# Depthwise convolution taps on VectorE: two running sums with a relaxed same-engine wait, and a new spread of taps over the projection phases

A Trainium2 kernel in raw Bass, reviewed for correctness before it was run.

## The reference

~~~python
import jax, jax.numpy as jnp
from jax import lax
import numpy as np
D_MODEL = 2048
BATCH = 1
SEQ = 512
DEPTH = 1
D_CONV = D_MODEL // 2
CONV_WIDTH = 31
D_POOL = D_MODEL // 2
POOL_WINDOWS = (2, 4, 8, 16)
N_POOL_GROUPS = len(POOL_WINDOWS)
POOL_GROUP_DIM = D_POOL // N_POOL_GROUPS
N_BRANCHES = 2
D_IN_PROJ = 2 * D_CONV + D_POOL + N_BRANCHES * D_MODEL
D_FF = 5632
FFN_CONV_WIDTH = 3
PLE_DIM = 256
EPS = 1e-6
kernel_name = "hybrid_conformer_pool_gated_block"
def rmsnorm(x, g):
    xf = x.astype(jnp.float32)
    y = xf * lax.rsqrt(jnp.mean(xf * xf, axis=-1, keepdims=True) + EPS) * g.astype(jnp.float32)
    return y.astype(x.dtype)
def layernorm(x, g, b):
    xf = x.astype(jnp.float32)
    mu = jnp.mean(xf, axis=-1, keepdims=True)
    var = jnp.mean(jnp.square(xf - mu), axis=-1, keepdims=True)
    y = (xf - mu) * lax.rsqrt(var + EPS) * g.astype(jnp.float32) + b.astype(jnp.float32)
    return y.astype(x.dtype)
def causal_depthwise_conv(u, w, b):
    k, c = w.shape
    y = lax.conv_general_dilated(
        u, w[:, None, :].astype(u.dtype),
        window_strides=(1,), padding=[(k - 1, 0)],
        dimension_numbers=("NWC", "WIO", "NWC"),
        feature_group_count=c)
    return y + b.astype(u.dtype)
def causal_pool_minus_self(u, window):
    uf = u.astype(jnp.float32)
    seq = uf.shape[1]
    cs = jnp.cumsum(uf, axis=1)
    shifted = jnp.pad(cs[:, :-window], ((0, 0), (window, 0), (0, 0)))
    count = jnp.minimum(jnp.arange(seq, dtype=jnp.float32) + 1.0, float(window))
    mean = (cs - shifted) / count[None, :, None]
    return (mean - uf).astype(u.dtype)
def setup_inputs(seed: int = 0) -> dict:
    key = jax.random.key(seed)
    ks = jax.random.split(key, 32)
    nrm = lambda k, shape, scale: jax.random.normal(k, shape, jnp.float32) * scale
    gain = lambda k, n: 1.0 + 0.01 * jax.random.normal(k, (n,), jnp.float32)
    return {
        "x": nrm(ks[0], (BATCH, SEQ, D_MODEL), 1.0),
        "p": nrm(ks[1], (DEPTH, BATCH, SEQ, PLE_DIM), 1.0),
        "mix_pre_g": gain(ks[2], D_MODEL),
        "w_in": nrm(ks[3], (D_MODEL, D_IN_PROJ), D_MODEL ** -0.5),
        "conv_a_w": nrm(ks[4], (CONV_WIDTH, D_CONV), CONV_WIDTH ** -0.5),
        "conv_a_b": nrm(ks[5], (D_CONV,), 0.01),
        "ln_a_g": gain(ks[6], D_CONV),
        "ln_a_b": nrm(ks[7], (D_CONV,), 0.01),
        "w_a_out": nrm(ks[8], (D_CONV, D_MODEL), D_CONV ** -0.5),
        "pool_w": nrm(ks[9], (N_POOL_GROUPS, POOL_GROUP_DIM, POOL_GROUP_DIM), POOL_GROUP_DIM ** -0.5),
        "pool_scale": 1.0 + 0.1 * jax.random.normal(ks[10], (D_POOL,), jnp.float32),
        "w_b_out": nrm(ks[11], (D_POOL, D_MODEL), D_POOL ** -0.5),
        "w_o": nrm(ks[12], (D_MODEL, D_MODEL), D_MODEL ** -0.5),
        "mix_post_g": gain(ks[13], D_MODEL),
        "ffn_pre_g": gain(ks[14], D_MODEL),
        "w_up": nrm(ks[15], (D_MODEL, 2 * D_FF), D_MODEL ** -0.5),
        "conv_f_w": nrm(ks[16], (FFN_CONV_WIDTH, 2 * D_FF), FFN_CONV_WIDTH ** -0.5),
        "conv_f_b": nrm(ks[17], (2 * D_FF,), 0.01),
        "w_down": nrm(ks[18], (D_FF, D_MODEL), D_FF ** -0.5),
        "ffn_post_g": gain(ks[19], D_MODEL),
        "w_ple": nrm(ks[20], (PLE_DIM, D_MODEL), PLE_DIM ** -0.5),
        "w_ple_gate": nrm(ks[21], (D_MODEL, D_MODEL), D_MODEL ** -0.5),
        "ple_post_g": gain(ks[22], D_MODEL),
    }
def reference(x, p, mix_pre_g, w_in, conv_a_w, conv_a_b, ln_a_g, ln_a_b, w_a_out,
              pool_w, pool_scale, w_b_out, w_o, mix_post_g, ffn_pre_g, w_up,
              conv_f_w, conv_f_b, w_down, ffn_post_g, w_ple, w_ple_gate, ple_post_g):
    bsz, seq, _ = x.shape
    for i in range(DEPTH):
        h = rmsnorm(x, mix_pre_g)
        proj = h @ w_in
        a_in, b_in, gates = jnp.split(proj, [2 * D_CONV, 2 * D_CONV + D_POOL], axis=-1)
        a_val, a_gate = jnp.split(a_in, 2, axis=-1)
        a = a_val * jax.nn.sigmoid(a_gate)
        a = causal_depthwise_conv(a, conv_a_w, conv_a_b)
        a = jax.nn.silu(layernorm(a, ln_a_g, ln_a_b))
        y_a = a @ w_a_out
        b_groups = b_in.reshape(bsz, seq, N_POOL_GROUPS, POOL_GROUP_DIM)
        pooled = jnp.stack(
            [causal_pool_minus_self(b_groups[:, :, g], w) for g, w in enumerate(POOL_WINDOWS)],
            axis=2)
        mixed = jnp.einsum("bsgc,gcd->bsgd", pooled, pool_w).reshape(bsz, seq, D_POOL)
        y_b = (mixed * pool_scale) @ w_b_out
        g_a, g_b = jnp.split(jax.nn.sigmoid(gates), N_BRANCHES, axis=-1)
        merged = g_a * y_a + g_b * y_b
        x = x + rmsnorm(merged @ w_o, mix_post_g)
        h2 = rmsnorm(x, ffn_pre_g)
        up = causal_depthwise_conv(h2 @ w_up, conv_f_w, conv_f_b)
        u_gate, u_val = jnp.split(up, 2, axis=-1)
        f = (jax.nn.gelu(u_gate, approximate=True) * u_val) @ w_down
        x = x + rmsnorm(f, ffn_post_g)
        e = (p[i] @ w_ple) * jax.nn.sigmoid(x @ w_ple_gate)
        x = x + rmsnorm(e, ple_post_g)
    return x
_drawn_inputs = setup_inputs
def setup_inputs(seed=0):
    import zlib
    import numpy as np
    out = dict(_drawn_inputs(seed))
    spreads = {}
    factors = {'mix_pre_g': 6.708,
     'conv_a_b': 23.226,
     'ln_a_g': 46.657,
     'ln_a_b': 49.544,
     'mix_post_g': 30.668,
     'ffn_pre_g': 36.441,
     'conv_f_b': 37.076,
     'ffn_post_g': 173.955,
     'ple_post_g': 200.0}
    for name, (base, spread) in spreads.items():
        noise = np.random.default_rng([zlib.crc32(name.encode()), seed]).standard_normal(out[name].shape)
        drawn = base * np.exp(spread * noise) if base else spread * noise
        out[name] = __import__('jax').numpy.asarray(drawn.astype(out[name].dtype))
    for name, factor in factors.items():
        out[name] = (out[name] * factor).astype(out[name].dtype)
    return out
~~~

## The kernel before

This version passed the check below.

Parts that the change does not touch are left out, as marked.

~~~python
from contextlib import ExitStack
import numpy as np
import concourse.bass as bass
from concourse import mybir
F32 = mybir.dt.float32
F32R = mybir.dt.float32r
ALU = mybir.AluOpType
ACT = mybir.ActivationFunctionType
P = 128
TOK = 512
BLK = TOK // P
D = 2048
DC = D // P
H = D // 2
HC = H // P
FF = 5632
FC = FF // P
CONV_W = 31
PAD = CONV_W - 1
WINDOWS = (2, 4, 8, 16)
PGD = H // len(WINDOWS)
PPAD = 16
FTAPS = 3
PLE = 256
PLEC = PLE // P
EPS = 1e-6
GRP = 4
NGRP = FC // GRP
UNIT = 8 * P
RAW, SLOTS, BANKS = 2, 4, 4
U_A = 0
U_B = U_A + 4 * HC
U_P = U_B + 2 * HC
U_M1 = U_P + 2
U_M2 = U_M1 + 3 * DC
U_O = U_M2 + 3 * DC
U_F = U_O + 2 * DC
U_L = U_F + 4 * FC + 8 * NGRP
U_G = U_L + 4
U_END = U_G + 2 * DC
T_A = DC
T_B = T_A + 2 * HC
T_P = T_B + HC
T_M1 = T_P + HC
T_M2 = T_M1 + 2 * DC
T_O = T_M2 + 2 * DC
T_F = T_O + DC
T_G = T_F + 2 * FC + DC * NGRP
Q_LN, Q_O, Q_X2, Q_F, Q_E = 0, HC, HC + DC, HC + 2 * DC, HC + 3 * DC
S_LN, S_X2, S_F, S_E = 0, HC, HC + DC, HC + 2 * DC
G_A, G_M1, G_M2, G_G = 0, HC, HC + DC, HC + 2 * DC
C_MIXPRE, C_MIXPOST, C_FFNPRE, C_FFNPOST, C_PLEPOST = 0, DC, 2 * DC, 3 * DC, 4 * DC
C_CAB = 5 * DC
C_LNG = C_CAB + HC
C_LNB = C_LNG + HC
C_PSC = C_LNB + HC
C_CAW = C_PSC + HC
C_CFB = C_CAW + CONV_W * HC
C_CFW = C_CFB + 2 * FC
C_ALL = C_CFW + FTAPS * 2 * FC
class At:
    def __init__(self, c, i=None, k=0):
        self.c, self.i, self.k = c, i, k
    def __add__(self, n):
        return At(self.c + n, self.i, self.k)
    def value(self):
        return self.c if self.i is None or self.k == 0 else self.i * self.k + self.c
    def slot(self, n):
        assert self.k % n == 0
        return self.c % n
    def raw_count(self):
        assert self.k % RAW == 0
        return At(16 * (self.c // RAW + 1), self.i, 16 * self.k // RAW)
class Tally:
    def __init__(self, eng, sem):
        self.eng, self.sem, self.at = eng, sem, At(0)
    def __call__(self, ins):
        ins.then_inc(self.sem, 1)
        self.at = self.at + 1
    def settle(self):
        self.eng.wait_ge(self.sem, self.at.value())
    def enter(self, i, per):
        self.base, self.at = self.at.c, At(self.at.c, i, per)
    def leave(self, n, per):
        assert self.at.c - self.base == per, f"the loop adds {self.at.c - self.base}, not {per}"
        self.at = At(self.base + n * per)
def build(nc, x, p, mix_pre_g, w_in, conv_a_w, conv_a_b, ln_a_g, ln_a_b, w_a_out, pool_w, pool_scale, w_b_out,
          w_o, mix_post_g, ffn_pre_g, w_up, conv_f_w, conv_f_b, w_down, ffn_post_g, w_ple, w_ple_gate,
          ple_post_g, out):
    xt_dram = nc.dram_tensor("xt_dram", (P, DC, TOK), F32, kind="Internal").ap()
    x2_dram = nc.dram_tensor("x2_dram", (P, DC, TOK), F32, kind="Internal").ap()
    ctx = ExitStack()
    with ctx:
        sem = lambda name: ctx.enter_context(nc.semaphore(name))
        cursor = [16512]
        def region(nbytes):
            at = cursor[0]
            cursor[0] += (nbytes + 63) // 64 * 64
            return at
        def place(name, shape, dt, offset):
            return nc.alloc_sbuf_tensor_at(name, shape, dt, offset=offset)
        FULL = DC * TOK * 4
        r_raw, r_whi, r_wlo = region(RAW * UNIT * 4), region(SLOTS * UNIT * 4), region(SLOTS * UNIT * 4)
        r1, r2, r3, r4 = region(FULL), region(FULL), region(FULL), region(FULL)
        r5 = region(HC * (PAD + TOK) * 4)
        w_raw = place("w_raw", [P, RAW, UNIT], F32, r_raw)
        w_hi = place("w_hi", [P, SLOTS, UNIT], F32R, r_whi)
        w_lo = place("w_lo", [P, SLOTS, UNIT], F32R, r_wlo)
        xg_hi = place("xg_hi", [P, DC, TOK], F32R, r1)
        xg_lo = place("xg_lo", [P, DC, TOK], F32R, r2)
        x2_back = place("x2_back", [P, DC, TOK], F32, r1)
        x3_hi = place("x3_hi", [P, DC, TOK], F32R, r2)
        y_nat = place("y_nat", [P, 2, BLK, TOK], F32, r2)
        xt = place("xt", [P, DC, TOK], F32, r3)
        pooled_hi = place("pooled_hi", [P, HC, TOK], F32R, r3)
        pooled_lo = place("pooled_lo", [P, HC, TOK], F32R, r3 + FULL // 2)
        merged = place("merged", [P, DC, TOK], F32, r3)
        x2 = place("x2", [P, DC, TOK], F32, r3)
        f_acc = place("f_acc", [P, DC, TOK], F32, r3)
        x3_lo = place("x3_lo", [P, DC, TOK], F32R, r3)
        x_nat = place("x_nat", [P, BLK, D], F32, r4)
        mixed_hi = place("mixed_hi", [P, HC, TOK], F32R, r4)
        mixed_lo = place("mixed_lo", [P, HC, TOK], F32R, r4 + FULL // 2)
        a_hi = place("a_hi", [P, HC, TOK], F32R, r4)
        a_lo = place("a_lo", [P, HC, TOK], F32R, r4 + FULL // 2)
        og = place("og", [P, DC, TOK], F32, r4)
# ... lines 127 to 133 left out
        pool_f = place("pool_f", [P, TOK], F32, r_pool + 12 * (PPAD + TOK))
        a_conv = place("a_conv", [P, HC, PAD + TOK], F32, r5)
        up_gate = place("up_gate", [P, 2 + TOK], F32, r5)
        up_val = place("up_val", [P, 2 + TOK], F32, r5 + 2112)
# ... lines 138 to 144 left out
        small = lambda name, shape: place(name, shape, F32, region(4 * int(np.prod(shape[1:]))))
        par = small("par", [P, C_ALL])
        ident = small("ident", [P, P])
        ones = small("ones", [P, P])
        diag = small("diag", [P, BLK, P])
        r_bc = small("r_bc", [P, TOK])
        sq = small("sq", [P, 2, TOK])
        acc = small("acc", [P, TOK])
        scaled = small("scaled", [P, TOK])
        sig = small("sig", [P, TOK])
        tmp = small("tmp", [P, TOK])
        conv_acc = small("conv_acc", [P, TOK])
        x_sums = small("x_sums", [P, 2 * BLK])
        x_sum = small("x_sum", [P, BLK])
# ... lines 159 to 163 left out
        ps = ctx.enter_context(nc.psum_tensor("ps", [P, 8, TOK], F32))
# ... lines 165 to 192 left out
        F_UP = lambda j: U_F if j == 0 else U_F + 4 * GRP + 24 * (j - 1)
        F_DOWN = lambda j: U_F + 4 * GRP + 24 * j + (4 * GRP if j < NGRP - 1 else 0)
        FT_UP = lambda j: T_F if j == 0 else T_F + 2 * GRP + 24 * (j - 1)
        FT_DOWN = lambda j: T_F + 2 * GRP + 24 * j + (2 * GRP if j < NGRP - 1 else 0)
        @block.sync
        def _(sp):
# ... lines 199 to 201 left out
            def load(u, src, width=P):
                if not (u.i is None and u.c < RAW):
                    sp.wait_ge(lo_ready, (u + (1 - RAW)).value())
                    sp.sem_inc(slots_freed, 1)
                s = u.slot(RAW)
                sp.dma_start(w_raw[:, s].rearrange("p (k n) -> p k n", n=width), src).then_inc(raw_in[s], 16)
            def column(u, w, col, halves=2):
                for h in range(halves):
                    load(u + h, w[:, 8 * h:8 * h + 8, bass.ds(col, P)])
            for h in range(2):
                for b in range(BLK):
# ... lines 213 to 229 left out
            def down(u, row, v):
                load(u, wdn[:, row:row + GRP, bass.ds(v, 2 * P)] if isinstance(row, int) else wdn[:, bass.ds(row, GRP), v:v + 2 * P], 2 * P)
            with sp.Fori(0, GRP) as c:
                column(At(F_UP(0), c, 4), wup, c * P)
# ... lines 234 to 279 left out
        def _(pe):
            pe.wait_ge(consts_ready, 2)
            def bank_free(t):
                if not (t.i is None and t.c < BANKS):
                    pe.wait_ge(tiles_taken, (t + (1 - BANKS)).value())
            def products(o, s, cols, hi, lo, start, stop):
                pe.matmul(o, w_hi[:, s, cols], hi, start=start, stop=False)
                pe.matmul(o, w_hi[:, s, cols], lo, start=False, stop=False)
                return pe.matmul(o, w_lo[:, s, cols], hi, start=False, stop=stop)
            def tile(u, t, hi, lo, chunks=DC, arrives=None):
                bank_free(t)
                for k in range(chunks):
                    if k % 8 == 0:
                        pe.wait_ge(lo_ready, (u + (k // 8 + 1)).value())
                    if arrives is not None:
                        pe.wait_ge(arrives, k + 1)
                    last = products(ps[:, t.slot(BANKS)], (u + k // 8).slot(SLOTS), slice(k % 8 * P, (k % 8 + 1) * P),
# ... lines 297 to 319 left out
            pe.wait_ge(par_ready, 1)
            n = CONV_W * HC // 2
            for j in range(2):
                pe.transpose(ps[:, B_PAR, C_CAW + j * n:C_CAW + (j + 1) * n], par_nat[0:n, 1 + j], ident[0:n, 0:n])
# ... lines 324 to 328 left out
            with pe.Fori(0, HC // 2) as i:
                for j in range(4):
                    tile(At(U_A + 2 * j, i, 8), At(T_A + j, i, 4), xg_hi, xg_lo, arrives=xg_ready if j == 0 else None)
            with pe.Fori(0, 2) as i:
                for j in range(4):
                    tile(At(U_B + 2 * j, i, 8), At(T_B + j, i, 4), xg_hi, xg_lo)
            for n in range(2):
                u = At(U_P + n)
                pe.wait_ge(lo_ready, (u + 1).value())
                for j in range(4):
                    g, mo = 2 * n + j // 2, j % 2
# ... lines 340 to 364 left out
            spread(3)
            def up(u, t, c, arrives=None):
                for j in range(2):
                    tile(u + (4 * c + 2 * j), t + (2 * c + j), xg_hi, xg_lo, arrives=arrives if j == 0 else None)
# ... lines 369 to 371 left out
            def down(u, t, half):
                for v in range(DC // 2):
                    pe.wait_ge(lo_ready, (u + (v + 1)).value())
                    for j in range(2):
                        bank_free(t + (2 * v + j))
# ... lines 377 to 383 left out
            with pe.Fori(0, (NGRP - 1) // 2) as i:
                for s in range(2):
                    for c in range(GRP):
                        up(At(F_UP(1 + s), i, 48), At(FT_UP(1 + s), i, 48), c)
                    pe.wait_ge(g_ready, At(GRP * (1 + s), i, 2 * GRP).value())
                    down(At(F_DOWN(s), i, 48), At(FT_DOWN(s), i, 48), s)
            pe.wait_ge(g_ready, FC)
# ... lines 391 to 427 left out
        def _(act):
            f = act.activation
            def split(u):
                act.wait_ge(raw_in[u.slot(RAW)], u.raw_count().value())
                f(w_hi[:, u.slot(SLOTS)], w_raw[:, u.slot(RAW)], ACT.Copy).then_inc(hi_ready, 1)
            def step(u, ahead=True):
                act.wait_ge(units_done, (u + 1).value())
                if ahead:
                    split(u + SLOTS)
            def standard_deviation(n, total, src):
                f(std[:], src, ACT.Sqrt, bias=eps[:], scale=1.0 / total).then_inc(std_ready, 1)
            for j, (v, n) in enumerate(((mix_pre_g, DC), (mix_post_g, DC), (ffn_pre_g, DC), (ffn_post_g, DC), (ple_post_g, DC),
                                        (conv_a_b, HC), (ln_a_g, HC), (ln_a_b, HC), (pool_scale, HC))):
                row = j * DC if j < 5 else C_CAB + (j - 5) * HC
                act.dma_start(par_nat[row:row + n, 0], v.rearrange("(c p) -> c p", p=P)).then_inc(par_in0, 16)
            taps = conv_a_w.rearrange("k (c p) -> (k c) p", p=P)
            n = CONV_W * HC // 2
            for j in range(2):
                act.dma_start(par_nat[0:n, 1 + j], taps[j * n:(j + 1) * n]).then_inc(par_in1, 16)
            act.dma_start(par_nat[0:2 * FC, 3], conv_f_b.rearrange("(c p) -> c p", p=P)).then_inc(par_in1, 16)
            for k in range(FTAPS):
                act.dma_start(par_nat[0:2 * FC, 4 + k], conv_f_w[k].rearrange("(c p) -> c p", p=P)).then_inc(par_in1, 16)
            act.wait_ge(par_ready, 1)
            for h in range(2):
                act.wait_ge(x_in[h], 16 * BLK)
                for b in range(BLK):
                    if h + b > 0:
                        act.wait_ge(x_squares, h * BLK + b)
                    f(sq[:].rearrange("p a t -> p (a t)"), x_nat[:, b, h * H:(h + 1) * H], ACT.Square,
                      accum_out=x_sums[:, h * BLK + b:h * BLK + b + 1]).then_inc(x_squares, 1)
                    for c in (2 * (h * BLK + b), 2 * (h * BLK + b) + 1):
                        act.wait_ge(x_turned, c + 1)
                        f(xg_hi[:, c], ps[:, c % BANKS], ACT.Identity, scale=par[:, C_MIXPRE + c:C_MIXPRE + c + 1]).then_inc(xg_hi_ready, 1)
                    if h == 1:
                        split(At(b))
# ... lines 463 to 465 left out
            def sigmoid(t):
                act.wait_ge(tiles_taken, (t + 1).value())
                f(sig[:], scaled[:], ACT.Sigmoid).then_inc(sigmoid_ready, 1)
            with act.Fori(0, HC // 2) as i:
# ... lines 470 to 481 left out
            for n in range(2):
                step(At(U_P + n))
                for j in range(4):
                    c = 4 * n + j
                    f(mixed_hi[:, c], ps[:, (T_P + c) % BANKS], ACT.Identity, scale=par[:, C_PSC + c:C_PSC + c + 1]).then_inc(mixed_hi_ready, 1)
            with act.Fori(0, 3 * DC // 16) as i:
                for j in range(4):
# ... lines 489 to 493 left out
            for j in range(4):
                u = At(U_M1 + 9 * DC // 4 + 3 * j)
                step(u)
                for c in (2 * j, 2 * j + 1):
                    act.wait_ge(centred, c + 1)
                    if c >= 2:
                        act.wait_ge(squares_added, c - 1)
                    f(sq[:, c % 2], a_conv[:, c, PAD:], ACT.Square).then_inc(squares_ready, 1)
                step(u + 1)
                sigmoid(At(T_M1 + 3 * DC // 2 + 2 * j))
# ... lines 504 to 506 left out
            for c in range(HC):
                act.wait_ge(ln_scaled, c + 1)
                if c > 0:
                    act.wait_ge(a_ready, c)
                f(tmp[:], scaled[:] if c % 2 == 0 else conv_acc[:], ACT.Silu, bias=par[:, C_LNB + c:C_LNB + c + 1]).then_inc(silu_ready, 1)
                act.wait_ge(silu_ready, c + 1)
                f(a_hi[:, c], tmp[:], ACT.Copy).then_inc(a_hi_ready, 1)
# ... lines 514 to 523 left out
            with act.Fori(0, DC // 4) as i:
                for j in range(4):
                    u = At(U_O + 2 * j, i, 8)
                    step(u)
                    step(u + 1)
                    act.wait_ge(tiles_taken, At(T_O + j - 1, i, 4).value())
                    f(og[:, bass.ds(i * 4 + j, 1)], ps[:, j:j + 1], ACT.Identity, scale=par[:, bass.ds(i * 4 + (C_MIXPOST + j), 1)])
                    f(sq[:, j % 2], ps[:, j], ACT.Square).then_inc(squares_ready, 1)
            act.wait_ge(sums_done, 2)
            standard_deviation(3, D, ps[:, B_SUM, 0:BLK])
            for c in range(DC):
                act.wait_ge(x2_ready, c + 1)
                f(xg_hi[:, c], x2[:, c], ACT.Identity, scale=par[:, C_FFNPRE + c:C_FFNPRE + c + 1]).then_inc(x2g_hi_ready, 1)
                if c >= 2:
                    act.wait_ge(squares_added, S_X2 + c - 1)
                f(sq[:, c % 2], x2[:, c], ACT.Square).then_inc(squares_ready, 1)
            def param(base, q):
                return par[:, q.c + base:q.c + base + 1] if q.i is None else par[:, bass.ds(q.i * q.k + (q.c + base), 1)]
            def up(u, t, q, half, first=False):
                def high(c):
                    act.wait_ge(ff_ready, (q + (c + 1)).value())
                    f(g_hi[:, half, c], ff_prod[:], ACT.Copy).then_inc(g_hi_ready, 1)
                def first_tap(dst, src, c, j):
                    act.wait_ge(tiles_taken, (t + (2 * c + j + 1)).value())
                    f(dst[:], src[:, 0:TOK], ACT.Identity, scale=param(C_CFW + j * FC, q + c),
                      bias=param(C_CFB + j * FC, q + c)).then_inc(first_tap_ready, 1)
                for c in range(GRP):
# ... lines 551 to 558 left out
                    step(u + (4 * c + 2))
                    act.wait_ge(gate_conv_ready, (q + (c + 1)).value())
                    f(gelu_g[:], gate_c[:], ACT.Gelu_apprx_tanh).then_inc(gelu_ready, 1)
                    step(u + (4 * c + 3))
# ... lines 563 to 573 left out
            for v in range(DC // 2):
                step(At(F_DOWN(NGRP - 1) + v))
                for j in range(2):
                    m = 2 * v + j
                    act.wait_ge(tiles_taken, FT_DOWN(NGRP - 1) + m + 1)
                    if m >= 2:
                        act.wait_ge(squares_added, S_F + m - 1)
                    f(sq[:, m % 2], f_acc[:, m], ACT.Square).then_inc(squares_ready, 1)
            for n in range(4):
                step(At(U_L + n))
# ... lines 584 to 591 left out
            def gate(u, t, m, j, ahead=True):
                step(u, ahead)
                step(u + 1, ahead)
                f(sig[:], ps[:, j], ACT.Sigmoid).then_inc(sigmoid_ready, 1)
                act.wait_ge(tiles_taken, (t + 1).value())
                act.wait_ge(squares_added, (m + (S_E + j - 1)).value())
                src = e_buf[:, bass.ds(m.i * m.k + (m.c + j), 1)] if m.i is not None else e_buf[:, m.c + j:m.c + j + 1]
                f(sq[:, j % 2], src, ACT.Square).then_inc(squares_ready, 1)
            with act.Fori(0, DC // 4 - 1) as i:
                for j in range(4):
# ... lines 602 to 613 left out
        def _(dve):
# ... lines 615 to 617 left out
            def split(u):
                dve.wait_ge(hi_ready, (u + 1).value())
                s = u.slot(SLOTS)
                dve.tensor_tensor(w_lo[:, s], w_raw[:, u.slot(RAW)], as_f32(w_hi[:, s]), ALU.subtract).then_inc(lo_ready, 1)
            def step(u):
                split(u + SLOTS)
            def scale_tile(dst, t):
                dve.tensor_tensor(dst, ps[:, t.slot(BANKS)], r_bc[:], ALU.mult).then_inc(tiles_taken, 1)
            def factor(n, dst=r_bc):
                dve.wait_ge(std_ready, n)
                op(dve.reciprocal(rstd[:], std[:]))
                op.settle()
                for b in range(BLK):
                    ins = dve.tensor_scalar(diag[:, b], ident[:], rstd[:, b:b + 1], None, ALU.mult)
                ins.then_inc(diag_ready, 1)
                dve.wait_ge(spread_done, n if n == 1 else n + 1)
                op(dve.tensor_copy(dst[:], ps[:, B_BC]))
                op.settle()
            def clear_acc():
                op(dve.memset(acc[:], 0.0))
                op.settle()
            def low(dst, src, hi, done):
                dve.tensor_tensor(dst, src, as_f32(hi), ALU.subtract).then_inc(done, 1)
            def scaled_low(dst, src, scale, hi, done):
                dve.scalar_tensor_tensor(out=dst, in0=src, scalar=scale, in1=as_f32(hi), op0=ALU.mult, op1=ALU.subtract).then_inc(done, 1)
            def normed(dst, src, g):
                op(dve.scalar_tensor_tensor(out=dst, in0=src, scalar=g, in1=r_bc[:], op0=ALU.mult, op1=ALU.mult))
            def add_squares(slot, made, added):
                dve.wait_ge(squares_ready, made)
                if not isinstance(added, int) or added > 0:
                    dve.wait_ge(squares_added, added)
                dve.tensor_tensor(acc[:], acc[:], sq[:, slot], ALU.add).then_inc(squares_added, 1)
            dve.wait_ge(par_turned, 1)
            dve.tensor_copy(par[:, 0:C_CAW], ps[:, B_PAR, 0:C_CAW]).then_inc(par_ready, 1)
            dve.wait_ge(par_ready, 1)
            for c in range(DC):
                dve.wait_ge(xg_hi_ready, c + 1)
                scaled_low(xg_lo[:, c], ps[:, c % BANKS], par[:, C_MIXPRE + c:C_MIXPRE + c + 1], xg_hi[:, c], xg_ready)
                dve.tensor_copy(xt[:, c], ps[:, c % BANKS]).then_inc(tiles_taken, 1)
                if c >= HC and c % 2 == 1:
                    split(At((c - HC) // 2))
            dve.wait_ge(x_squares, 2 * BLK)
            dve.tensor_tensor(x_sum[:], x_sums[:, 0:BLK], x_sums[:, BLK:2 * BLK], ALU.add).then_inc(x_sums_ready, 1)
            dve.wait_ge(par_turned, 2)
            op(dve.tensor_copy(par[:, C_CAW:C_CFB], ps[:, B_PAR, C_CAW:C_CFB]))
            op(dve.tensor_copy(par[:, C_CFB:C_ALL], ps[:, B_PAR2, 0:C_ALL - C_CFB]))
            dve.wait_ge(consts_ready, 3 + PPAD)
            factor(1)
            op(dve.memset(a_conv[:, :, 0:PAD], 0.0))
            clear_acc()
            def conv_taps(c, first, last):
                chunk = lambda k: flat(a_conv[:, bass.ds(c, 1), k:k + TOK])
                for k in range(first, last):
                    weight = par[:, bass.ds(c + (C_CAW + k * HC), 1)]
                    op.settle()
                    if k == 0:
                        op(dve.tensor_scalar(conv_acc[:], chunk(0), weight, par[:, bass.ds(c + C_CAB, 1)], ALU.mult, ALU.add))
                    else:
                        dst = chunk(PAD) if k == CONV_W - 1 else conv_acc[:]
                        op(dve.scalar_tensor_tensor(out=dst, in0=chunk(k), scalar=weight, in1=conv_acc[:], op0=ALU.mult, op1=ALU.add))
                if last == CONV_W:
                    op.settle()
                    op(dve.tensor_tensor(acc[:], acc[:], chunk(PAD), ALU.add))
            per = 2 + CONV_W + 1
            with dve.Fori(0, HC // 2) as i:
                op.enter(i, per)
                for j in range(2):
                    u, t = At(U_A + 4 * j, i, 8), At(T_A + 2 * j, i, 4)
                    taps = ((5, 11), (11, 17), (17, 24), (24, CONV_W)) if j == 1 else ((0, 0), (0, 0), (0, 0), (0, 5))
                    step(u)
                    conv_taps(i, *taps[0])
                    step(u + 1)
                    scale_tile(scaled[:], t)
                    conv_taps(i, *taps[1])
                    step(u + 2)
                    conv_taps(i, *taps[2])
                    step(u + 3)
                    scale_tile(tmp[:], t + 1)
                    dve.wait_ge(tiles_taken, (t + 2).value())
                    dve.wait_ge(sigmoid_ready, At(G_A + j + 1, i, 2).value())
                    op(dve.tensor_tensor(flat(a_conv[:, bass.ds(i * 2 + j, 1), PAD:]), tmp[:], sig[:], ALU.mult))
                    conv_taps(i, *taps[3])
            op.leave(HC // 2, per)
            def gated(dst, t, sigmoids, done):
                dve.wait_ge(sigmoid_ready, sigmoids.value())
                dve.tensor_tensor(dst, ps[:, t.slot(BANKS)], sig[:], ALU.mult).then_inc(done, 1)
            op(dve.memset(u_pool[:, 0:PPAD], 0.0))
            dve.wait_ge(xt_out, 16)
            def pooled_low(c):
                dve.wait_ge(pooled_hi_ready, c + 1)
                low(pooled_lo[:, c], pool_f[:], pooled_hi[:, c], pooled_ready)
            for c in range(HC):
                w = WINDOWS[c // 2]
                step(At(U_B + 2 * c))
                if c > 0:
                    pooled_low(c - 1)
                conv_taps(HC // 2, 4 * c, min(4 * c + 4, CONV_W))
                step(At(U_B + 2 * c + 1))
                scale_tile(u_pool[:, PPAD:], At(T_B + c))
                dve.wait_ge(tiles_taken, T_B + c + 1)
                have, s = 1, u_pool
                while have < w:
                    dst = s_pool[:, have.bit_length() % 2]
                    op.settle()
                    op(dve.tensor_tensor(dst[:, 2 * have - 1:], s[:, 2 * have - 1:], s[:, have - 1:PPAD + TOK - have], ALU.add))
                    s, have = dst, 2 * have
                op.settle()
                op(dve.tensor_tensor(pool_f[:, 0:w - 1], s[:, PPAD:PPAD + w - 1], inv_count[:, 0:w - 1], ALU.mult))
                op.settle()
                op(dve.tensor_tensor(pool_f[:, 0:w - 1], pool_f[:, 0:w - 1], u_pool[:, PPAD:PPAD + w - 1], ALU.subtract))
                dve.scalar_tensor_tensor(out=pool_f[:, w - 1:], in0=s[:, PPAD + w - 1:], scalar=1.0 / w,
                                         in1=u_pool[:, PPAD + w - 1:], op0=ALU.mult, op1=ALU.subtract).then_inc(pool_f_ready, 1)
                dve.wait_ge(pool_f_ready, c + 1)
            pooled_low(HC - 1)
            for n in range(2):
                step(At(U_P + n))
                for j in range(4):
                    c = 4 * n + j
                    dve.wait_ge(mixed_hi_ready, c + 1)
                    scaled_low(mixed_lo[:, c], ps[:, (T_P + c) % BANKS], par[:, C_PSC + c:C_PSC + c + 1], mixed_hi[:, c], tiles_taken)
            per = CONV_W + 1
            with dve.Fori(0, 3 * DC // 16) as i:
                op.enter(i, per)
                for j in range(4):
                    c = i + (HC // 2 + 1)
                    taps = ((8 * j, 8 * j + 3), (8 * j + 3, 8 * j + 5), (8 * j + 5, min(8 * j + 8, CONV_W)))
                    u, t = At(U_M1 + 3 * j, i, 12), At(T_M1 + 2 * j, i, 8)
                    step(u)
                    conv_taps(c, *taps[0])
                    step(u + 1)
                    scale_tile(scaled[:], t)
                    conv_taps(c, *taps[1])
                    step(u + 2)
                    gated(flat(merged[:, bass.ds(i * 4 + j, 1)]), t + 1, At(G_M1 + j + 1, i, 4), tiles_taken)
                    conv_taps(c, *taps[2])
            op.leave(3 * DC // 16, per)
            op.settle()
            dve.tensor_scalar(acc[:], acc[:], 1.0 / H, None, ALU.mult).then_inc(mean_sum_ready, 1)
            dve.wait_ge(spread_done, 2)
            op(dve.tensor_copy(tmp[:], ps[:, B_BC]))
            clear_acc()
            for j in range(4):
                u, t = At(U_M1 + 9 * DC // 4 + 3 * j), At(T_M1 + 3 * DC // 2 + 2 * j)
                step(u)
                for c in (2 * j, 2 * j + 1):
                    dve.tensor_tensor(a_conv[:, c, PAD:], a_conv[:, c, PAD:], tmp[:], ALU.subtract).then_inc(centred, 1)
                step(u + 1)
                scale_tile(scaled[:], t)
                for c in (2 * j, 2 * j + 1):
                    add_squares(c % 2, Q_LN + c + 1, S_LN + c)
                step(u + 2)
                gated(merged[:, 3 * DC // 4 + j], t + 1, At(G_M1 + 3 * DC // 4 + j + 1), tiles_taken)
            factor(2, dst=acc)
            n_buf = (scaled, conv_acc)
            for c in range(HC):
                if c >= 2:
                    dve.wait_ge(silu_ready, c - 1)
                dve.scalar_tensor_tensor(out=n_buf[c % 2][:], in0=a_conv[:, c, PAD:], scalar=par[:, C_LNG + c:C_LNG + c + 1],
                                         in1=acc[:], op0=ALU.mult, op1=ALU.mult).then_inc(ln_scaled, 1)
                if c > 0:
                    dve.wait_ge(a_hi_ready, c)
                    low(a_lo[:, c - 1], tmp[:], a_hi[:, c - 1], a_ready)
            dve.wait_ge(a_hi_ready, HC)
            low(a_lo[:, HC - 1], tmp[:], a_hi[:, HC - 1], a_ready)
            with dve.Fori(0, DC // 4) as i:
                for j in range(4):
# ... lines 784 to 788 left out
                    gated(tmp[:], t + 1, At(G_M2 + j + 1, i, 4), tiles_taken)
                    dve.wait_ge(tiles_taken, (t + 2).value())
                    m = flat(merged[:, bass.ds(i * 4 + j, 1)])
                    dve.tensor_tensor(m, m, tmp[:], ALU.add).then_inc(merged_ready, 1)
            clear_acc()
            for c in range(DC):
                dve.wait_ge(merged_hi_ready, c + 1)
                low(xg_lo[:, c], merged[:, c], xg_hi[:, c], merged_split)
            with dve.Fori(0, DC // 4) as i:
                for j in range(4):
                    u, t = At(U_O + 2 * j, i, 8), At(T_O + j, i, 4)
                    step(u)
                    step(u + 1)
                    dve.wait_ge(squares_ready, At(Q_O + j + 1, i, 4).value())
                    dve.wait_ge(tiles_taken, t.value())
                    dve.tensor_tensor(acc[:], acc[:], sq[:, j % 2], ALU.add).then_inc(tiles_taken, 1)
            factor(3)
            clear_acc()
            dve.wait_ge(xt_in, 16)
            t_buf = (scaled, conv_acc)
            def x2_tail(c):
                dve.wait_ge(x2g_hi_ready, c + 1)
                scaled_low(xg_lo[:, c], x2[:, c], par[:, C_FFNPRE + c:C_FFNPRE + c + 1], xg_hi[:, c], x2g_ready)
                add_squares(c % 2, Q_X2 + c + 1, S_X2 + c)
            for c in range(DC):
                op(dve.tensor_tensor(t_buf[c % 2][:], og[:, c], r_bc[:], ALU.mult))
                op.settle()
                dve.tensor_tensor(x2[:, c], xt[:, c], t_buf[c % 2][:], ALU.add).then_inc(x2_ready, 1)
                if c > 0:
                    x2_tail(c - 1)
# ... lines 819 to 821 left out
            def param(base, q):
                return par[:, q.c + base:q.c + base + 1] if q.i is None else par[:, bass.ds(q.i * q.k + (q.c + base), 1)]
            def up(u, t, q, half, first=False):
                def last_taps(dst, src, c, j, tally):
                    dve.wait_ge(first_tap_ready, At(2 * (q.c + c) + j + 1, q.i, 2 * q.k).value())
                    dve.wait_ge(tiles_taken, (t + (2 * c + j + 1)).value())
                    op(dve.scalar_tensor_tensor(out=dst[:], in0=src[:, 1:1 + TOK], scalar=param(C_CFW + 2 * FC + j * FC, q + c),
                                                in1=dst[:], op0=ALU.mult, op1=ALU.add))
                    op.settle()
                    tally(dve.scalar_tensor_tensor(out=dst[:], in0=src[:, 2:2 + TOK], scalar=param(C_CFW + 4 * FC + j * FC, q + c),
                                                   in1=dst[:], op0=ALU.mult, op1=ALU.add))
                def product(c):
                    last_taps(val_c, up_val, c, 1, op)
                    op.settle()
                    dve.wait_ge(gelu_ready, (q + (c + 1)).value())
                    dve.tensor_tensor(ff_prod[:], gelu_g[:], val_c[:], ALU.mult).then_inc(ff_ready, 1)
                def product_low(c):
                    dve.wait_ge(g_hi_ready, (q + (c + 1)).value())
                    low(g_lo[:, half, c], ff_prod[:], g_hi[:, half, c], g_ready)
                for c in range(GRP):
# ... lines 842 to 856 left out
            def down(u, t, last=False):
                for v in range(DC // 2):
                    step(u + v)
                    for j in range(2):
                        m = 2 * v + j
                        dve.tensor_tensor(f_acc[:, m], f_acc[:, m], ps[:, (t + m).slot(BANKS)], ALU.add).then_inc(tiles_taken, 1)
                        if last and m > 0:
                            add_squares((m - 1) % 2, Q_F + m, S_F + m - 1)
# ... lines 865 to 867 left out
            dve.wait_ge(f_zero, 1)
            per = 2 * GRP * 3
            with dve.Fori(0, (NGRP - 1) // 2) as i:
                op.enter(i, per)
                for s in range(2):
                    up(At(F_UP(1 + s), i, 48), At(FT_UP(1 + s), i, 48), At(GRP * (1 + s), i, 2 * GRP), 1 - s)
                    down(At(F_DOWN(s), i, 48), At(FT_DOWN(s), i, 48))
            op.leave((NGRP - 1) // 2, per)
            for k in range(PLEC):
                dve.wait_ge(p_hi_ready, k + 1)
# ... lines 878 to 883 left out
            for n in range(4):
# ... lines 885 to 889 left out
                for c in range(4 * n, 4 * n + 4):
                    normed(t_buf[c % 2][:], f_acc[:, c], par[:, C_FFNPOST + c:C_FFNPOST + c + 1])
                    op.settle()
                    dve.tensor_tensor(x2_back[:, c], x2_back[:, c], t_buf[c % 2][:], ALU.add).then_inc(x3_ready, 1)
                    if c > 0:
                        x3_low(c - 1)
            x3_low(DC - 1)
            def gate(u, t, m, j, ahead=True):
# ... lines 898 to 900 left out
                n = m + j
                e = flat(e_buf[:, bass.ds(m.i * m.k + n.c, 1)]) if m.i is not None else e_buf[:, n.c]
                dve.wait_ge(sigmoid_ready, (n + (G_G + 1)).value())
                dve.tensor_tensor(e, e, sig[:], ALU.mult).then_inc(tiles_taken, 1)
                add_squares(j % 2, (n + (Q_E + 1)).value(), (n + S_E).value())
            with dve.Fori(0, DC // 4 - 1) as i:
                for j in range(4):
# ... lines 908 to 911 left out
            for c in range(DC):
                normed(t_buf[c % 2][:], e_buf[:, c], par[:, C_PLEPOST + c:C_PLEPOST + c + 1])
                op.settle()
                dve.tensor_tensor(x2_back[:, c], x2_back[:, c], t_buf[c % 2][:], ALU.add).then_inc(y_ready, 1)
NAMES = ["x", "p", "mix_pre_g", "w_in", "conv_a_w", "conv_a_b", "ln_a_g", "ln_a_b", "w_a_out", "pool_w", "pool_scale",
         "w_b_out", "w_o", "mix_post_g", "ffn_pre_g", "w_up", "conv_f_w", "conv_f_b", "w_down", "ffn_post_g", "w_ple",
         "w_ple_gate", "ple_post_g"]
def kernel(**inputs):
# ... lines 920 to 923 left out
    for name in NAMES:
        a = np.ascontiguousarray(inputs[name])
        arrays[f"in_{name}"] = a
        args.append(nc.dram_tensor(f"in_{name}", a.shape, mybir.dt.from_np(a.dtype), kind="ExternalInput").ap())
    out = nc.dram_tensor("out_0", (1, TOK, D), F32, kind="ExternalOutput").ap()
# ... lines 929 to 932 left out
~~~

## The change

The 31-tap causal convolution was one chain in which every tap waited for the tap before it. The change keeps two running sums, even taps in `conv_acc` and odd taps in `sq[:, 1]`, so that a tap needs only the tap two before it. `settle(but=1)` then leaves the latest operation in flight, which hides the VectorE completion latency. A final add joins the two sums into the padded chunk, and the taps are dealt out anew over the A and B phases.

~~~diff
--- before.py
+++ after.py
@@ -76,10 +76,10 @@
         self.eng, self.sem, self.at = eng, sem, At(0)
     def __call__(self, ins):
         ins.then_inc(self.sem, 1)
         self.at = self.at + 1
-    def settle(self):
-        self.eng.wait_ge(self.sem, self.at.value())
+    def settle(self, but=0):
+        self.eng.wait_ge(self.sem, (self.at + -but).value())
     def enter(self, i, per):
         self.base, self.at = self.at.c, At(self.at.c, i, per)
     def leave(self, n, per):
         assert self.at.c - self.base == per, f"the loop adds {self.at.c - self.base}, not {per}"
@@ -666,25 +666,30 @@
             op(dve.memset(a_conv[:, :, 0:PAD], 0.0))
             clear_acc()
             def conv_taps(c, first, last):
                 chunk = lambda k: flat(a_conv[:, bass.ds(c, 1), k:k + TOK])
+                sums = (conv_acc[:], sq[:, 1])
                 for k in range(first, last):
                     weight = par[:, bass.ds(c + (C_CAW + k * HC), 1)]
-                    op.settle()
+                    op.settle(but=1)
                     if k == 0:
-                        op(dve.tensor_scalar(conv_acc[:], chunk(0), weight, par[:, bass.ds(c + C_CAB, 1)], ALU.mult, ALU.add))
+                        op(dve.tensor_scalar(sums[0], chunk(0), weight, par[:, bass.ds(c + C_CAB, 1)], ALU.mult, ALU.add))
+                    elif k == 1:
+                        op(dve.tensor_scalar(sums[1], chunk(1), weight, None, ALU.mult))
                     else:
-                        dst = chunk(PAD) if k == CONV_W - 1 else conv_acc[:]
-                        op(dve.scalar_tensor_tensor(out=dst, in0=chunk(k), scalar=weight, in1=conv_acc[:], op0=ALU.mult, op1=ALU.add))
+                        op(dve.scalar_tensor_tensor(out=sums[k % 2], in0=chunk(k), scalar=weight, in1=sums[k % 2],
+                                                    op0=ALU.mult, op1=ALU.add))
                 if last == CONV_W:
                     op.settle()
+                    op(dve.tensor_tensor(chunk(PAD), sums[0], sums[1], ALU.add))
+                    op.settle()
                     op(dve.tensor_tensor(acc[:], acc[:], chunk(PAD), ALU.add))
-            per = 2 + CONV_W + 1
+            per = 2 + CONV_W + 2
             with dve.Fori(0, HC // 2) as i:
                 op.enter(i, per)
                 for j in range(2):
                     u, t = At(U_A + 4 * j, i, 8), At(T_A + 2 * j, i, 4)
-                    taps = ((5, 11), (11, 17), (17, 24), (24, CONV_W)) if j == 1 else ((0, 0), (0, 0), (0, 0), (0, 5))
+                    taps = ((7, 13), (13, 19), (19, 26), (26, CONV_W)) if j == 1 else ((0, 0), (0, 0), (0, 0), (0, 7))
                     step(u)
                     conv_taps(i, *taps[0])
                     step(u + 1)
                     scale_tile(scaled[:], t)
@@ -705,14 +710,15 @@
             dve.wait_ge(xt_out, 16)
             def pooled_low(c):
                 dve.wait_ge(pooled_hi_ready, c + 1)
                 low(pooled_lo[:, c], pool_f[:], pooled_hi[:, c], pooled_ready)
+            B_TAPS = (0, 6, 12, 17, 22, 25, 28, 30, CONV_W)
             for c in range(HC):
                 w = WINDOWS[c // 2]
                 step(At(U_B + 2 * c))
                 if c > 0:
                     pooled_low(c - 1)
-                conv_taps(HC // 2, 4 * c, min(4 * c + 4, CONV_W))
+                conv_taps(HC // 2, B_TAPS[c], B_TAPS[c + 1])
                 step(At(U_B + 2 * c + 1))
                 scale_tile(u_pool[:, PPAD:], At(T_B + c))
                 dve.wait_ge(tiles_taken, T_B + c + 1)
                 have, s = 1, u_pool
@@ -734,9 +740,9 @@
                 for j in range(4):
                     c = 4 * n + j
                     dve.wait_ge(mixed_hi_ready, c + 1)
                     scaled_low(mixed_lo[:, c], ps[:, (T_P + c) % BANKS], par[:, C_PSC + c:C_PSC + c + 1], mixed_hi[:, c], tiles_taken)
-            per = CONV_W + 1
+            per = CONV_W + 2
             with dve.Fori(0, 3 * DC // 16) as i:
                 op.enter(i, per)
                 for j in range(4):
                     c = i + (HC // 2 + 1)
~~~

## The check

The check is the build for the chip, then a run in the instruction-level simulator with its race detector on. The run must end, and the outputs must be finite and agree with the reference within bounds. The ways it can end:

A. it passes
B. a data race: two accesses to the same memory (SBUF, PSUM or DRAM) that nothing orders, a PSUM bank conflict among them
C. a semaphore race: a wait that different increments can meet, or an increment or clear that is not ordered with a wait and can change what the wait sees
D. deadlock or hang: instructions wait on each other for ever, whether the build finds the cycle, the simulator stops, or the run times out
E. NaN or inf turns up in an output or on the way
F. wrong values: finite, but they differ from the reference by more than the check allows
G. a read of memory that was never written or still holds another tile's data, or an access out of bounds
H. the build refuses the kernel: no space, an operand or instruction that the hardware rules do not allow, or a check of the builder such as low-precision accumulation
I. the chip stops the program with an error

## The review, before the run

**The relaxed wait.** `settle(but=1)` waits for every tallied VectorE operation except the newest. That is right when the newest is the neighbouring tap, which works on the other sum. It is wrong whenever the newest operation produced something the tap reads. So each place where `conv_taps` is entered needs its newest tallied operation identified.

**A loop, j = 0 (least trusted).** The order is `op(dve.tensor_tensor(flat(a_conv[:, bass.ds(i * 2 + j, 1), PAD:]), tmp[:], sig[:], ALU.mult))`, then at once `conv_taps(i, *taps[3])` with `taps[3] = (0, 7)`.
- In trip i = 0 the write goes to chunk 0, columns 30 to 541. Tap 0 reads chunk c = i = 0, columns 0 to 511. They overlap in 482 columns.
- On entry the tally stands at base. The gate product makes it base + 1, and tap 0 waits for base + 1 - 1 = base. `clear_acc()` already settled that value before the loop.
- No other wait lies between the two instructions. The waits on `tiles_taken` and `sigmoid_ready` come before the product.
- Tap 0 may therefore read `a_conv` while the product is still in flight. The old full `op.settle()` covered exactly this.
- Tap 1 waits for base + 1 and is ordered. Only tap 0 of trip 0 is exposed.

Being on one engine does not save it. The Trainium skill's VectorE page says the drain between operations does not make a same-engine read-after-write safe without a semaphore. The kernel agrees: it waits on its own increments elsewhere, as in `dve.wait_ge(tiles_taken, (t + 2).value())` before reading `tmp`.

**A loop, other entries.**
- Trip 0, j = 1 writes chunk 1 while taps 26 to 30 read chunk 0: safe.
- Trips 1 to 3 write chunks 2i and 2i+1 and read chunk i, which an earlier trip wrote and settled: safe.
- Tap 26 may leave the gate product in flight, but tap 24 is covered: safe.

**B phase.** Before tap 0 the newest operation is the `u_pool` memset, which is unrelated. Chunk 4 was written in trip 2. Later entries leave at most the `pool_f` subtract in flight; its readers are held by `pool_f_ready`, as before. `B_TAPS` covers 0 to 31 without a gap. Safe.

**M1 loop.** Chunks 5 to 7 were written long before. At the start of a trip the newest operation is the add into `acc`, which no tap reads. Safe.

**The sums.** Tap k reads what tap k-2 wrote, and at most one operation is left out of the wait. The join `tensor_tensor(chunk(PAD), sums[0], sums[1], ALU.add)` follows a full settle and is followed by another. The next convolution therefore cannot overwrite a sum still being read, and writing `chunk(PAD)` cannot overtake taps reading it.

**Borrowing `sq[:, 1]`.** ScalarE's first squares are ordered by `dve.wait_ge(x_squares, 2 * BLK)`. Its next shown writes wait for `centred`, which follows the last join and a full settle. Safe.

**Counts.** The A loop makes 2 products + 31 taps + join + acc add = 35, equal to `2 + CONV_W + 2`. M1 makes 33, equal to `CONV_W + 2`. The assertion in `leave` holds. `At + -1` gives i·per + c - 1, never negative here.

**Shapes and numerics.** Both sums are fp32 [128, 512]. Tap 1 starts its sum with a plain multiply, so nothing unwritten is read. The bias enters once. Reassociating 31 fp32 terms is harmless. In program order the values are right, so the fault should show as an ordering violation rather than wrong numbers.

Chances: A 5, B 88, C 1, D 1, E 1, F 2, G 1, H 1, I 0.
Forecast: B.

## The result

The version failed with a data race.

~~~text
RaceCondition: Single-core race (core 0)
READ(a_conv_77) without proper synchronization with prior op WRITE(a_conv_77) which is DVE instruction #55, but this READ is only synchronized with DVE instructions through #54.
Prior Instruction I-7199 : DVE TensorTensor out=[dt.float32@a_conv_77_set:R[DVE_tmp_7206][[4336, 128], [1, 512]]] in=[dt.float32@tmp_96_set:[[512, 128], [1, 512]], dt.float32@sig_95_set:[[512, 128], [1, 512]]] op=AluOpType.mult  update:S[dve_chain]++1
Current Instruction I-7213 : DVE TensorScalarPtr out=[dt.float32@conv_acc_97_set:[[512, 128], [1, 512]]] in=[dt.float32@a_conv_77_set:R[DVE_tmp_7218][[4336, 128], [1, 512]], dt.float32@par_87_set:R[DVE_tmp_7224][[712, 128], [1, 1]], dt.float32@par_87_set:R[DVE_tmp_7230][[712, 128], [1, 1]]] op0=AluOpType.mult reverse0=False op1=AluOpType.add reverse1=False apply_transpose=False is_tensor_scalar_addr=False is_scalar_tensor_tensor=False is_tensor_tensor_scan=False negate_second_output=False  update:S[dve_chain]++1
~~~

## The repair

A later version passed the same check. Against the failing version:

~~~diff
--- before.py
+++ after.py
@@ -664,19 +664,19 @@
             dve.wait_ge(consts_ready, 3 + PPAD)
             factor(1)
             op(dve.memset(a_conv[:, :, 0:PAD], 0.0))
             clear_acc()
             def conv_taps(c, first, last):
                 chunk = lambda k: flat(a_conv[:, bass.ds(c, 1), k:k + TOK])
                 sums = (conv_acc[:], sq[:, 1])
                 for k in range(first, last):
                     weight = par[:, bass.ds(c + (C_CAW + k * HC), 1)]
-                    op.settle(but=1)
+                    op.settle(but=1 if k > 0 else 0)
                     if k == 0:
                         op(dve.tensor_scalar(sums[0], chunk(0), weight, par[:, bass.ds(c + C_CAB, 1)], ALU.mult, ALU.add))
                     elif k == 1:
                         op(dve.tensor_scalar(sums[1], chunk(1), weight, None, ALU.mult))
                     else:
                         op(dve.scalar_tensor_tensor(out=sums[k % 2], in0=chunk(k), scalar=weight, in1=sums[k % 2],
                                                     op0=ALU.mult, op1=ALU.add))
                 if last == CONV_W:
                     op.settle()
~~~

## Why

**The fault.** `conv_taps` now waits with `op.settle(but=1)` before every tap, tap 0 included. The line `self.eng.wait_ge(self.sem, (self.at + -but).value())` then leaves out the newest tallied operation, whatever that operation is. Between neighbouring taps it works on the other running sum. At the entry to tap 0 it can be the producer of the data that tap 0 reads.

That happens in the A loop at j = 0. The gate product is tallied:

`op(dve.tensor_tensor(flat(a_conv[:, bass.ds(i * 2 + j, 1), PAD:]), tmp[:], sig[:], ALU.mult))`

The next statement is `conv_taps(i, *taps[3])` with `taps[3] = (0, 7)`. The product writes chunk 2i and tap 0 reads chunk i, so they meet only at i = 0. The product writes columns 30 to 541 and tap 0 reads columns 0 to 511.

**The order of events in trip 0.**
- Before the loop, `clear_acc()` leaves the tally at some base and settles it.
- The product makes the tally base + 1.
- Tap 0 waits for base + 1 - 1 = base, which was met before the loop began. It can start with the product still in flight.

**The message.** The prior instruction multiplies `tmp` by `sig` into `a_conv`: the gate product. The current one reads `a_conv`, takes two scalars from `par`, multiplies and adds into `conv_acc`: tap 0, the only tap with a bias.

The numbers fit as well. Counting the VectorE compute instructions printed above from 1:
- 1 copy of `par`, 32 in the transpose loop, 4 splits, 1 for `x_sum` and 2 more copies of `par` make 40.
- `factor(1)` adds 6 and the two memsets add 2, which makes 48.
- Trip 0, j = 0 then has two splits, one scale, two splits and one scale, which are #49 to #54. The product is #55.

The count assumes that no counted VectorE instruction stands in the left-out lines 615 to 617. On it, #54 is the scale into `tmp`. Its completion was awaited by `dve.wait_ge(tiles_taken, (t + 2).value())` just before the product. That explains "only synchronized with DVE instructions through #54". The `dve_chain` wait of tap 0 reaches back only to #48.

**The repair.** One line changes: `op.settle(but=1 if k > 0 else 0)`. Tap 0 now waits for base + 1, which is the product's own completion increment. That is a true ordering of the read after the write, so it cures the fault and does not merely silence the check. The later version passed.

Taps 1 to 30 keep the relaxed wait. Tap 1 waits for the tally less the newest, which is tap 0, and so still covers the product. Tap k with k ≥ 2 reads the sum of tap k-2, and only the newest operation is left out of the wait.

The repair also makes tap 0 wait fully in the B phase, in the M1 loop and in later trips of the A loop. No overlap with the newest operation was found there, so those waits are stricter than needed.

**What has nothing to do with it.** The passing version keeps the second sum in `sq[:, 1]`, the join, `B_TAPS`, the new A-loop split and both changed `per` values.

**Not settled.** No output values of the failing version are shown, so whether any number would have been wrong is open. Another repair, a plain `op.settle()` after the product, should serve too (not run).

## On a chip

Possibly, but nothing shown proves it for this shape: no run on a chip is given. The Trainium skill's VectorE page says that the drain does not make a same-engine read after a write safe without a semaphore, and it measured stale data where the next operation read the tail of what had just been written. Tap 0 does not read the product's last 30 columns and reads column 511 at the end of its own stream, so timing may happen to hide the fault, but nothing in the kernel guarantees that.

## The review in hindsight

The review was right, in the letter and in the place. The deciding step was to ask, at each entry to `conv_taps`, which tallied operation is newest. It then set the j = 0 gate product against "tap 0 waits for base + 1 - 1 = base" and counted the overlap of 482 columns in trip 0. The message names exactly this pair.

It also rightly cleared the sums, the borrowed `sq[:, 1]` and the counts of 35 and 33. All of these survive in the passing version.

One statement is loose: for the M1 loop it says "At the start of a trip the newest operation is the add into `acc`". In the first trip the newest tallied operation is instead the last in-place subtract into `pool_f`, since the eighth pooling step comes after the last B-phase taps. No tap reads `pool_f`, so the conclusion stands.

## What to carry to other kernels

When a full wait is relaxed to leave the newest N operations in flight, check the first N instructions after every entry to the relaxed code, not only its steady state. For each, name the newest N counted operations before it and ask whether it reads what they wrote, or overwrites what they read or wrote. Where the indices depend on the trip, test each trip, the first included: here chunk 2i and chunk i meet only at i = 0. Program order on VectorE is no substitute for the wait.
